# A change to a kernel

A Trainium2 kernel in Tile for eight cores. Each change is traced through the code before it is run; then its result is given, and at the end why.

## The inputs

From the reference program:

~~~python
D_MODEL = 1024
BATCH = 1
SEQ = 512
DEPTH = 1
MIX_WIDTH = D_MODEL
CONV_WIDTH = MIX_WIDTH // 2
CONV_GROUPS = 8
CONV_K = 3
MLSTM_HEADS = 4
MLSTM_V_DIM = (MIX_WIDTH - CONV_WIDTH) // MLSTM_HEADS
MLSTM_QK_DIM = MLSTM_V_DIM // 2
CHUNK = 128
D_FF = 2816
FFN_RESIDUAL_SCALE = 0.5
EPS = 1e-6
NEG_INF = -1e30
IN_SIZES = (CONV_WIDTH, CONV_WIDTH, CONV_WIDTH,
            MLSTM_HEADS * MLSTM_QK_DIM, MLSTM_HEADS * MLSTM_QK_DIM,
            MLSTM_HEADS * MLSTM_V_DIM, MLSTM_HEADS * MLSTM_V_DIM,
            2 * MLSTM_HEADS, 2 * MLSTM_HEADS)
W_IN_COLS = sum(IN_SIZES)
kernel_name = "hybrid_conv_mlstm_macaron_sandwich_encoder"
_drawn_inputs = setup_float32
def setup_float32(seed: int = 0) -> dict:
    key = jax.random.key(0)
    ks = jax.random.split(key, 20)
    H = MLSTM_HEADS
    def nrm(k, shape, scale):
        return jax.random.normal(k, shape, jnp.float32) * scale
    def gain(k, n):
        return 1.0 + 0.05 * jax.random.normal(k, (DEPTH, n), jnp.float32)
    f_bias = jnp.tile(jnp.linspace(3.0, 6.0, H, dtype=jnp.float32), 2)[None, :] + nrm(ks[12], (DEPTH, 2 * H), 0.1)
    return {
        'x': jax.random.normal(ks[0], (BATCH, SEQ, D_MODEL), jnp.float32),
        'norm_ffn1_pre': gain(ks[1], D_MODEL),
        'norm_ffn1_post': gain(ks[2], D_MODEL),
        'w_ffn1_in': nrm(ks[3], (DEPTH, D_MODEL, 2 * D_FF), D_MODEL ** -0.5),
        'w_ffn1_out': nrm(ks[4], (DEPTH, D_FF, D_MODEL), D_FF ** -0.5),
        'norm_mix_pre': gain(ks[5], D_MODEL),
        'norm_mix_post': gain(ks[6], D_MODEL),
        'w_mix_in': nrm(ks[7], (DEPTH, D_MODEL, W_IN_COLS), D_MODEL ** -0.5),
        'conv_w': nrm(ks[8], (DEPTH, CONV_K, CONV_WIDTH), CONV_K ** -0.5),
        'conv_b': nrm(ks[9], (DEPTH, CONV_WIDTH), 0.02),
        'gate_i_bias': nrm(ks[10], (DEPTH, 2 * H), 0.1),
        'gate_f_bias': f_bias,
        'mlstm_norm': gain(ks[11], H * MLSTM_V_DIM),
        'w_mix_out': nrm(ks[13], (DEPTH, MIX_WIDTH, D_MODEL), MIX_WIDTH ** -0.5),
        'norm_ffn2_pre': gain(ks[14], D_MODEL),
        'norm_ffn2_post': gain(ks[15], D_MODEL),
        'w_ffn2_in': nrm(ks[16], (DEPTH, D_MODEL, 2 * D_FF), D_MODEL ** -0.5),
        'w_ffn2_out': nrm(ks[17], (DEPTH, D_FF, D_MODEL), D_FF ** -0.5),
    }
def setup_float32(seed=0):
    import zlib
    import numpy as np
    out = dict(_drawn_inputs(seed))
    spreads = {}
    factors = {'conv_b': 4.499, 'gate_i_bias': 8.0, 'mlstm_norm': 3.206, 'norm_ffn2_post': 3.637}
    for name, (base, spread) in spreads.items():
        noise = np.random.default_rng([zlib.crc32(name.encode()), seed]).standard_normal(out[name].shape)
        drawn = base * np.exp(spread * noise) if base else spread * noise
        out[name] = __import__('jax').numpy.asarray(drawn.astype(out[name].dtype))
    for name, factor in factors.items():
        out[name] = (out[name] * factor).astype(out[name].dtype)
    return out
def setup_inputs():
    return {k: jnp.asarray(v).astype(jnp.bfloat16) for k, v in setup_float32(0).items()}
~~~

## The kernel

This version passes the check below. Parts that the changes do not touch are left out, as marked.

~~~python
from contextlib import contextmanager
import concourse.bass as bass
from concourse import mybir
from concourse.masks import make_identity
BF = mybir.dt.bfloat16
F32 = mybir.dt.float32
I32 = mybir.dt.int32
ALU = mybir.AluOpType
ACT = mybir.ActivationFunctionType
ET = mybir.EngineType
AX = mybir.AxisListType
G8 = [list(range(8))]
EPS = 1e-6
D = 1024
FF = 352
MS = [128, 128, 96]
LNSET = "natural_log_exp_and_others"
SILUSET = "silu_and_others"
DOUBLE = {
    "hT", "sg", "gs", "ur", "pnsq", "pnl", "pnr", "pn_z", "pn_xg", "pn_zg", "rsq", "ur_c", "bg_c", "prsq", "prl", "prr", "pr_g", "pr_xn0", "pr_xn1", "E", "den", "hx", "hh", "hs", "hj",
    "hl", "hr", "yt", "xb", "xf0", "xf1", "cgs", "eo_", "fn_xs", "fn_l", "fn_ss", "fn_r",
}
def input_shard_spec():
    r = ("core_a", "core_b", "hbm")
    return {"w_ffn1_out": (None, r, None), "w_ffn2_out": (None, r, None)}
PARTS = [[(0, 4), (4, 4)], [(0, 4), (4, 2), (6, 2)]]
class K:
    def __init__(self, tc, ins, outs):
        self.tc, self.nc, self.ins, self.out = tc, tc.nc, ins, outs[0]
    def pt(self, tag, shape, dtype=F32):
        return self.psum.tile(shape, dtype, name=f"ps_{tag}", tag=tag, bufs=6 if tag == "big" else 2)
    def wt(self, name, shape, dtype=F32):
        return self.work.tile(shape, dtype, name=name, tag=name, bufs=2 if name in DOUBLE else 1)
    def ct(self, name, shape, dtype=F32):
        return self.const.tile(shape, dtype, name=name)
    def warm(self, n, tag="big", cols=512):
        for _ in range(n):
            p = self.pt(tag, [128, cols])
            self.nc.tensor.matmul(p[:], lhsT=self.onesb[:], rhs=self.wz[:, 0:cols], start=True, stop=True)
    def load_ffn_in(self, name, tile, ks):
        w = self.ins[name]
        for k in ks:
            for gu in range(2):
                src = w[0, 256 * k : 256 * (k + 1), bass.ds(self.pid * FF + gu * 2816, FF)]
                self.nc.sync.dma_start(out=tile[:, 2 * k : 2 * k + 2, gu, :], in_=src.rearrange("(k p) f -> p k f", p=128))
    def load_ffn_out(self, name, tile):
        nc, w = self.nc, self.ins[name]
        nc.sync.dma_start(out=tile[:, 0:2, :], in_=w[0, 0:256, :].rearrange("(k p) f -> p k f", p=128))
        nc.sync.dma_start(out=tile[0:96, 2, :], in_=w[0, 256:352, :])
    def ldx(self, c, hfs):
        for hf in hfs:
            r = 384 - 128 * c if hf else 128 * c
            self.nc.sync.dma_start(out=self.xt[c][hf][:], in_=self.ins["x"][0, r : r + 128, :])
    def load_x(self):
        self.xt = [[self.ct(f"xt{c}{hf}", [128, D], BF) for hf in range(2)] for c in range(2)]
        self.vg = self.ct("vg", [8, 128], BF)
        self.nc.scalar.dma_start(out=self.vg[:], in_=self.ins["norm_ffn1_pre"][0, :].rearrange("(f p) -> f p", p=128))
        self.ldx(0, (0, 1))
    def loads(self):
# ... lines 60 to 85 left out
        wm = ins["w_mix_in"]
        def cols(dst, col, n):
            nc.sync.dma_start(out=dst, in_=wm[0, :, bass.ds(col, n)].rearrange("(k p) f -> p k f", p=128))
        self.wall = self.ct("wall", [128, 8, 260], BF)
# ... lines 90 to 96 left out
        self.wmo = self.ct("wmo", [128, 2, D], BF)
        for j in (1, 2, 0):
            cols(self.wconv[:, :, j, :], h * 128 + 512 * j, 128)
    def loads_late(self):
        nc, h = self.nc, self.h
        nc.vector.memset(self.wo[:, :, 0:1], 0.0)
        nc.vector.memset(self.wmo[:, :, 0:1], 0.0)
        wm = self.ins["w_mix_in"]
        for dst, col in ((self.wo[:], h * 128 + 2560),):
            nc.sync.dma_start(out=dst, in_=wm[0, :, bass.ds(col, 128)].rearrange("(k p) f -> p k f", p=128))
        for j in range(2):
            nc.sync.dma_start(out=self.wmo[:, j, :], in_=self.ins["w_mix_out"][0, bass.ds(h * 128 + 512 * j, 128), :])
    def loads2(self):
        nc = self.nc
        nc.vector.memset(self.w1i[:, :, :, 0:1], 0.0)
        nc.vector.memset(self.w1o[:, :, 0:1], 0.0)
        self.load_ffn_in("w_ffn2_in", self.w1i, range(4))
        self.load_ffn_out("w_ffn2_out", self.w1o)
    def consts(self):
# ... lines 116 to 121 left out
        nc.vector.memset(self.wz[:], 0.0)
        self.eps = self.ct("eps", [128, 1], F32)
        nc.vector.memset(self.eps[:], EPS)
        self.ident = self.ct("ident", [128, 128], F32)
        self.rev = self.ct("rev", [128, 128], F32)
        for t, pat, base, cm in ((self.ident, 1, 0, -1), (self.rev, 1, -127, 1)):
            nc.gpsimd.affine_select(
                out=t[:], in_=self.ones[:], pattern=[[pat, 128]], compare_op=ALU.is_equal, fill=0.0, base=base, channel_multiplier=cm
            )
        self.identb = self.ct("identb", [128, 128], BF)
        nc.vector.tensor_copy(self.identb[:], self.ident[:])
        self.revb = self.ct("revb", [128, 128], BF)
        nc.vector.tensor_copy(self.revb[:], self.rev[:])
    def setup_small(self):
        nc = self.nc
        self.pidv = nc.vector.partition_id()
        self.half = nc.tensor.partition_id() % 2
        pv = self.pt("small", [128, 64], BF)
        nc.tensor.transpose(pv[:], self.vr[:], self.identb[0:64, 0:64])
        self.vec = self.ct("vec", [128, 64], F32)
        nc.vector.tensor_copy(self.vec[:], pv[:])
        nc.vector.tensor_scalar(self.vec[:, 0:8], self.vec[:, 0:8], 0.5, None, ALU.mult)
        nc.vector.tensor_scalar(self.vec[:, 32:40], self.vec[:, 32:40], 0.5, None, ALU.mult)
        self.vec2 = self.ct("vec2", [128, 8], F32)
        nc.vector.tensor_tensor(self.vec2[:], self.vec[:, 16:24], self.vec[:, 24:32], ALU.mult)
        po = self.pt("small", [128, 8, 64], BF)
        for f in range(8):
            nc.tensor.transpose(po[:, f, :], self.xo[:, 128 * f : 128 * f + 128], self.identb[0:64, 0:64])
        self.xT = [self.ct(f"xT0_{c}", [128, 8, 32], F32) for c in range(2)]
        for c in range(2):
            nc.scalar.copy(self.xT[c][:, :, 0:16], po[:, :, 32 * c : 32 * c + 16])
            nc.scalar.copy(self.xT[c][:, :, 16:32], po[:, :, 32 * c + 16 : 32 * c + 32][:, :, ::-1])
    def setup_mixer(self):
        nc = self.nc
        g = nc.gpsimd
        def sel(dst, src, pat, base, cm):
            g.affine_select(out=dst, in_=src, pattern=[[pat, 128]], compare_op=ALU.is_ge, fill=0.0, base=base, channel_multiplier=cm)
        neg1 = self.ct("neg1", [128, 128], BF)
        g.memset(neg1[:], -1.0)
# ... lines 161 to 164 left out
        self.rowm = {}
        for n, src, st, b, cm in (("X", neg1, 1, 0, -1), ("O", self.onesb, -1, -1, 1), ("Y", neg1, 1, -127, 1)):
            t = self.rowm[n] = self.ct("rowm" + n, [128, 2, 128], BF)
            k = 1 if n == "O" else 0
            sel(t[:, k, :], src[:], st, b, cm)
            g.memset(t[:, 1 - k, :], 1.0 if n == "O" else -1.0)
        self.m32 = self.ct("m32", [128, 32], F32)
        m = self.ct("m32_", [128, 32], F32)
        g.tensor_tensor(m[:], self.ident[:, 0:32], self.ident[:, 32:64], ALU.add)
        g.tensor_tensor(m[:], m[:], self.ident[:, 64:96], ALU.add)
        g.tensor_tensor(m[:], m[:], self.ident[:, 96:128], ALU.add)
        g.tensor_copy(self.m32[:, 0:16], m[:, 0:16])
        g.tensor_copy(self.m32[:, 16:32], m[:, 16:32][:, ::-1])
        self.neg = self.ct("neg", [128, 256], F32)
        g.memset(self.neg[:], -3e38)
        self.e0 = self.ct("e0", [128, 1], F32)
        g.memset(self.e0[:], 0.0)
        g.memset(self.e0[0:1, :], 1.0)
        self.lf = self.ct("g_lf", [128, 3, 3], F32)
        g.memset(self.lf[:], 0.0)
        self.u = self.ct("u", [128, 258], BF)
        g.memset(self.u[:, 0:1], 0.0)
        self.v1 = self.ct("v1", [128, 4, 130], BF)
        g.memset(self.v1[:, :, 128:130], 1.0)
    def setup_mixer2(self):
# ... lines 190 to 197 left out
        self.cw = self.ct("cw", [128, 3], F32)
        nc.vector.tensor_copy(self.cw[:, 0:1], self.vec[:, bass.ds(half * 2 + 40, 1)])
        nc.vector.tensor_copy(self.cw[:, 1:2], self.vec[:, 41:42])
        nc.vector.tensor_copy(self.cw[:, 2:3], self.vec[:, bass.ds(42 - half * 2, 1)])
        self.dg = self.ct("dg", [128, 3, 128], BF)
        for i in range(3):
            nc.gpsimd.tensor_scalar(self.dg[:, i, :], self.identb[:], self.cw[:, i : i + 1], None, ALU.mult)
    def rsqrt_act(self, ss, name, n, shape):
        nc = self.nc
        l = self.wt(name + "l", shape)
        nc.scalar.activation(l[:], ss, ACT.Ln, bias=self.eps[:], scale=1.0 / n)
        r = self.wt(name + "r", shape)
        nc.scalar.activation(r[:], l[:], ACT.Exp, scale=-0.5)
        return r
    def g1(self):
        nc = self.nc
        pg = self.pt("small", [128, 8], BF)
        nc.tensor.transpose(pg[:], self.vg[:], self.identb[0:8, 0:8])
        self.g1c = self.ct("g1c", [128, 8], F32)
        nc.vector.tensor_copy(self.g1c[:], pg[:])
# ... lines 218 to 221 left out
        for hf in hfs:
# ... lines 223 to 228 left out
        for hf, f0, n, pt, eng in parts:
# ... lines 230 to 245 left out
        hl = self.wt(f"rs_h{c}", [128, 2, 2], BF)
# ... lines 247 to 250 left out
        for hf in range(2):
# ... lines 252 to 275 left out
    def glu(self, j, pg, pu, hT, rb):
# ... lines 277 to 282 left out
        else:
# ... lines 284 to 288 left out
            nc.vector.tensor_tensor(hT[0:m, j, :], ur[0:m, :], sg[0:m, :], ALU.mult)
    def ffn(self, c, xn, wi, wo, send, kouter=None, rha=False, evac="vsvs", rb=None, pre=0):
        nc = self.nc
        hT = self.wt("hT", [128, 3, 256], BF)
        if kouter is not None:
            ps = [[self.pt("big", [128, 256]) for _ in range(2)] for _ in range(3)]
            def mm(j, gu, k):
                m = MS[j]
                nc.tensor.matmul(
                    ps[j][gu][0:m, :], lhsT=wi[:, k, gu, 128 * j : 128 * j + m], rhs=xn(k), start=k == 0, stop=k == 7
                )
# ... lines 300 to 312 left out
        else:
            for j in range(3):
# ... lines 315 to 325 left out
                yield
        def put(part, f, n, po, eng):
            f -= PARTS[c][part][0]
            if rha:
                src = po.rearrange("p e (s a) -> p e s a", a=32)
                dst = send[part][:, :, 2 * f : 2 * (f + n), :].rearrange("p s (e h) a -> p e s (h a)", h=2)
            else:
                src = po.rearrange("p e (h s a) -> p (e h) s a", h=2, a=16)
                dst = send[part][:, :, 2 * f : 2 * (f + n), :].rearrange("p s f a -> p f s a")
            if eng == "v":
                nc.vector.tensor_copy(dst, src)
            else:
                nc.scalar.copy(dst, src)
        def mms(po, f, step, js):
            for e in range(step):
                for j in js:
                    m = MS[j]
                    nc.tensor.matmul(
                        po[:, e, :],
                        lhsT=wo[0:m, j, 128 * (f + e) : 128 * (f + e) + 128],
                        rhs=hT[0:m, j, :],
                        start=e == 0 and j == 0,
                        stop=e == step - 1 and j == 2,
                    )
# ... lines 350 to 367 left out
    def exchanges(self, dsts):
        with self.tc.collective(replica_groups=G8, shared_outs=dsts, sems=len(dsts)) as cc:
            self.cc, self.sems = cc, list(cc.sems)
            yield
    def exchange(self, parts, **pattern):
        for d, s in parts:
            sem = self.sems.pop(0)
            n = self.cc.remote_dma_broadcast_einops(d, s, remote_sem=sem, **pattern)
            self.cc.wait_inc(sem, n, acquire=[d])
    def a2a(self, recv, send, g=slice(None)):
        self.exchange(
            [(r[:], s[:].rearrange("p s f a -> p s (f a)")) for r, s in zip(recv[g], send[g])], rearrange="R P S F -> S P R F"
        )
    def reduce8(self, c, recv, parts=(0, 1, 2)):
        y = self.pt("small", [128, 8, 32])
        for i, ((f, n), part) in enumerate(zip(PARTS[c], recv)):
            for r in range(8 if i in parts else 0):
                self.nc.tensor.matmul(
                    y[:, f : f + n, :],
                    lhsT=self.identb[:],
                    rhs=part[:, r, :].rearrange("p (f a) -> p f a", a=32),
                    start=r == 0,
                    stop=r == 7,
                )
        return y
    def sum8(self, eng, part, y, name):
        n = part.shape[2]
        a = self.wt(name + "a", [128, 4, n])
        eng.tensor_tensor(a[:], part[:, 0:4, :], part[:, 4:8, :], ALU.add)
        eng.tensor_tensor(a[:, 0:2, :], a[:, 0:2, :], a[:, 2:4, :], ALU.add)
        eng.tensor_tensor(y, a[:, 0, :], a[:, 1, :], ALU.add)
    def reduce8v(self, c, recv):
        self.r8y = self.wt("r8y", [128, 8, 32])
        for (f, n), part in zip(PARTS[c], recv):
            self.sum8(self.nc.vector, part, self.r8y[:, f : f + n, :].rearrange("p f a -> p (f a)"), "r8")
            yield
    def reduce8p(self, c, recv):
        assert len(recv) == 2
        y0 = self.wt("r8z", [128, 4, 32])
        self.sum8(self.nc.gpsimd, recv[0], y0[:].rearrange("p f a -> p (f a)"), "r8")
        y = self.reduce8(c, recv, (1,))
        return y0, y
    def reduce4(self, c, recv):
        y = self.pt("small", [128, 8, 32])
        for g in range(2):
            for hf in range(2):
                for i in range(4):
                    self.nc.tensor.matmul(
                        y[:, 4 * g : 4 * g + 4, 16 * hf : 16 * hf + 16],
                        lhsT=self.identb[:],
                        rhs=recv[g][:, 2 * i + hf, :].rearrange("p (f a) -> p f a", a=16),
                        start=i == 0,
                        stop=i == 3,
                    )
        return y
    def vecb(self, i):
        return self.vec[:, 8 * i : 8 * i + 8].unsqueeze(2).broadcast_to([128, 8, 32])
    def featsum(self, sq):
        ss = self.pt("small", [128, 32])
        for f in range(8):
            self.nc.tensor.matmul(ss[:], lhsT=self.onesb[:], rhs=sq[:, f, :], start=f == 0, stop=f == 7)
        return ss
    def chain_rows(self, c, reduce, recv, gpost, gpre, dst, rows):
        nc = self.nc
        xT = self.xT[c]
        fused = gpost != 0
        if fused:
            xg = self.wt("pn_xg", [128, 8, 32])
            nc.vector.tensor_tensor(xg[:], xT[:], self.vecb(gpre), ALU.mult)
        y = reduce(c, recv)
        sq = self.wt("pnsq", [128, 8, 32], BF)
        z = self.wt("pn_z", [128, 8, 32])
        if isinstance(y, tuple):
            y0, y = y
            nc.gpsimd.tensor_tensor(sq[:, 0:4, :], y0[:], y0[:], ALU.mult)
            nc.gpsimd.tensor_tensor(z[:, 0:4, :], y0[:], self.vecb(gpost)[:, 0:4, :], ALU.mult)
            fs = slice(4, 8)
        else:
            fs = slice(0, 8)
        nc.scalar.activation(sq[:, fs, :], y[:, fs, :], ACT.Square)
        if fused:
            zg = self.wt("pn_zg", [128, 8, 32])
            nc.vector.tensor_tensor(zg[:], y[:], self.vec2[:].unsqueeze(2).broadcast_to([128, 8, 32]), ALU.mult)
        nc.vector.tensor_tensor(z[:, fs, :], y[:, fs, :], self.vecb(gpost)[:, fs, :], ALU.mult)
        yield
        ss = self.featsum(sq)
        r = self.rsqrt_act(ss[:], "pn", D, [128, 32])
        xn = [self.wt(f"pr_xn{g}", [128, 4, 32], BF) for g in range(2)]
        x1 = self.xT[c] = self.ct(f"x1_{c}_{gpost}", [128, 8, 32])
        def make_x1():
            nc.vector.tensor_tensor(z[:], z[:], r[:].unsqueeze(1).broadcast_to([128, 8, 32]), ALU.mult)
            nc.vector.tensor_tensor(x1[:], z[:], xT[:], ALU.add)
        if not fused:
            make_x1()
        for g in range(2):
            fs = slice(4 * g, 4 * g + 4)
            if fused:
                nc.vector.tensor_tensor(zg[:, fs, :], zg[:, fs, :], r[:].unsqueeze(1).broadcast_to([128, 4, 32]), ALU.mult)
                nc.vector.tensor_tensor(xn[g][:], zg[:, fs, :], xg[:, fs, :], ALU.add)
            else:
                gv = self.vec[:, 8 * gpre + 4 * g : 8 * gpre + 4 * g + 4].unsqueeze(2).broadcast_to([128, 4, 32])
                nc.vector.tensor_tensor(xn[g][:], x1[:, fs, :], gv, ALU.mult)
        if fused:
            make_x1()
        elif c == 0:
            yield
        for g in range(2):
            if fused:
                self.exchange([(dst[g], xn[g][:].rearrange("p f a -> p (f a)"))], repeat="R P F -> S P R F")
            else:
                self.exchange([(dst[g], xn[g][:].rearrange("p f (h a) -> p (f h) a", a=16))], repeat="R P F a -> S P F (R a)")
            yield
        sq = self.wt("prsq", [128, 8, 32], BF)
        nc.scalar.activation(sq[:], x1[:], ACT.Square)
        yield
        ss = self.featsum(sq)
        r = self.rsqrt_act(ss[:], "pr", D, [128, 32])
        self.exchange([(rows[:], r[:])], repeat="R P F -> S P R F")
        yield
    def chain(self, c, reduce, recv, gpost, gpre, rsqrt, dst, last=False):
        nc = self.nc
        y = reduce(c, recv)
        sq = self.wt("pnsq", [128, 8, 32], BF)
        nc.scalar.activation(sq[:], y[:], ACT.Square)
        z = self.wt("pn_z", [128, 8, 32])
        nc.vector.tensor_tensor(z[:], y[:], self.vecb(gpost), ALU.mult)
        yield
        ss = self.featsum(sq)
        r = rsqrt(ss[:], "pn", D, [128, 32])
        rb = r[:].unsqueeze(1).broadcast_to([128, 8, 32])
        nc.vector.tensor_tensor(z[:], z[:], rb, ALU.mult)
        if last:
            xb = self.wt("xb", [128, 8, 32], BF)
            nc.vector.tensor_tensor(xb[:, :, 0:16], z[:, :, 0:16], self.xT[c][:, :, 0:16], ALU.add)
            nc.vector.tensor_tensor(xb[:, :, 16:32][:, :, ::-1], z[:, :, 16:32], self.xT[c][:, :, 16:32], ALU.add)
            yield
            pf = self.pt("small", [32, 8, 128], BF)
            for f in range(8):
                nc.tensor.transpose(pf[:, f, :], xb[:, f, :], self.identb[:])
            xf = [self.wt(f"xf{g}", [32, 512], BF) for g in range(2)]
            nc.vector.tensor_copy(xf[0][:], pf[:, 0:4, :].rearrange("p f c -> p (f c)"))
            nc.scalar.copy(xf[1][:], pf[:, 4:8, :].rearrange("p f c -> p (f c)"))
            out = self.out
            self.exchange([(dst[g][:], xf[g][:]) for g in range(2)], repeat="R P F -> S P R F")
            for g in range(2):
                o = out[0, 128 * c : 128 * c + 128, 512 * g : 512 * g + 512].rearrange("(r a) d -> a r d", a=16)
                nc.sync.dma_start(out=o, in_=dst[g][0:16, :, :])
                o = out[0, 384 - 128 * c : 512 - 128 * c, 512 * g : 512 * g + 512].rearrange("(r a) d -> a r d", a=16)
                nc.sync.dma_start(out=o[:, ::-1, :], in_=dst[g][16:32, :, :])
            yield
            return
        x1 = self.ct(f"x1_{c}_{gpost}", [128, 8, 32])
        nc.vector.tensor_tensor(x1[:], z[:], self.xT[c][:], ALU.add)
        self.xT[c] = x1
        yield
        sq = self.wt("prsq", [128, 8, 32], BF)
        nc.scalar.activation(sq[:], x1[:], ACT.Square)
        xg = self.wt("pr_g", [128, 8, 32])
        nc.vector.tensor_tensor(xg[:], x1[:], self.vecb(gpre), ALU.mult)
        yield
        ss = self.featsum(sq)
        r = rsqrt(ss[:], "pr", D, [128, 32])
        xn = [self.wt(f"pr_xn{g}", [128, 4, 32], BF) for g in range(2)]
        for g in range(2):
            nc.vector.tensor_tensor(
                xn[g][:], xg[:, 4 * g : 4 * g + 4, :], r[:].unsqueeze(1).broadcast_to([128, 4, 32]), ALU.mult
            )
        yield
        self.exchange([(dst[g], xn[g][:].rearrange("p f a -> p (f a)")) for g in range(2)], repeat="R P F -> S P R F")
        yield
    def last(self, c, recv, gpost, dst, whole):
        nc = self.nc
        x = self.pt("small", [128, 256], BF)
        y = self.pt("small", [128, 8, 32])
        for f in range(8):
            nc.tensor.transpose(x[32 * (f // 2) : 32 * (f // 2) + 32, 128 * (f % 2) : 128 * (f % 2) + 128], self.xb1[:, f, :], self.identb[:])
        xt = self.wt("la_x", [128, 256])
        nc.vector.tensor_copy(xt[:], x[:])
        self.warm(3)
        for (f, n), part in zip(PARTS[c], recv):
            for r in range(8):
                nc.tensor.matmul(
                    y[:, f : f + n, :], lhsT=self.identb[:], rhs=part[:, r, :].rearrange("p (f a) -> p f a", a=32), start=r == 0, stop=r == 7
                )
        sq = self.wt("pnsq", [128, 8, 32], BF)
        nc.scalar.activation(sq[:], y[:], ACT.Square)
        yg = self.wt("la_y", [128, 8, 32], BF)
        gv = self.vecb(gpost)
        nc.vector.tensor_tensor(yg[:, :, 0:16], y[:, :, 0:16], gv[:, :, 0:16], ALU.mult)
        nc.vector.tensor_tensor(yg[:, :, 16:32][:, :, ::-1], y[:, :, 16:32], gv[:, :, 16:32], ALU.mult)
        self.warm(1)
        ss = self.featsum(sq)
        sc = self.wt("la_s", [128, 1])
        j = self.wt("la_j", [128, 32])
        nc.vector.tensor_tensor_reduce(out=j[:], in0=ss[:], in1=self.m32[:], scale=1.0, scalar=0.0, op0=ALU.mult, op1=ALU.add, accum_out=sc[:])
        r = self.rsqrt_act(sc[:], "la", D, [128, 1])
        t = self.pt("small", [128, 256], BF)
        for f in range(8):
            nc.tensor.transpose(t[32 * (f // 2) : 32 * (f // 2) + 32, 128 * (f % 2) : 128 * (f % 2) + 128], yg[:, f, :], self.identb[:])
        xf = self.wt("la_o", [128, 256], BF)
        nc.vector.scalar_tensor_tensor(xf[:], t[:], r[:], xt[:], ALU.mult, ALU.add)
        self.exchange([(dst[q], xf[32 * q : 32 * q + 32, :]) for q in range(4)], repeat="R P F -> S P R F")
        for q in range(2):
            cs = slice(512 * q, 512 * q + 512)
            o = self.out[0, 128 * c : 128 * c + 128, cs].rearrange("(r a) d -> a r d", a=16)
            nc.sync.dma_start(out=o, in_=whole[q][0:16, :, :])
            o = self.out[0, 384 - 128 * c : 512 - 128 * c, cs].rearrange("(r a) d -> a r d", a=16)
            nc.scalar.dma_start(out=o[:, ::-1, :], in_=whole[q][16:32, :, :])
    def own(self, c, k):
        return self.xm[c][k // 4][:, bass.ds(self.half + 2 * (k % 4), 1), :].rearrange("p h t -> p (h t)")
    def oth(self, c, k):
        return self.xm[c][k // 4][:, bass.ds(2 * (k % 4) + 1 - self.half, 1), :].rearrange("p h t -> p (h t)")
    def rows(self, c, half, ps=slice(None)):
        return self.rw[c][ps, :, bass.ds(half * 16, 16)]
    def mx_vkq(self, c):
        nc = self.nc
        po = self.pt("big", [128, 196])
        pv = self.pt("big", [128, 132])
        p = self.pt("big", [128, 128])
        for ks in (range(4), range(4, 8)):
            for k in ks:
                nc.tensor.matmul(po[:], lhsT=self.oth(c, k), rhs=self.wall[:, k, 64:260], start=k == 0, stop=k == 7)
            yield
            for k in ks:
# ... lines 592 to 599 left out
        dj = self.wt("dj", [128, 128])
        for i, hf in enumerate((half, 1 - half)):
            nc.vector.tensor_tensor_reduce(
                out=s3(dj[:]), in0=self.rows(c, hf), in1=s3(self.ident[:]), scale=1.0, scalar=0.0, op0=ALU.mult, op1=ALU.add, accum_out=rc[:, i : i + 1]
            )
        nc.vector.scalar_tensor_tensor(self.Gt[:, 2 + c, :], po[:, 192:196], rc[:, 1:2], self.gb[:], ALU.mult, ALU.add)
        nc.vector.scalar_tensor_tensor(self.Gt[:, c, :], pv[:, 128:132], rc[:, 0:1], self.gb[:], ALU.mult, ALU.add)
        yield
        nc.vector.tensor_tensor(s3(self.kT[:, c, :]), s3(p[64:128, :]), self.rows(c, half, slice(64, 128)), ALU.mult)
# ... lines 609 to 651 left out
    def mx_conv_taps(self):
        pcv = self.pt("small", [128, 256])
        for i in range(3):
            self.nc.tensor.matmul(pcv[:], lhsT=self.dg[:, i, :], rhs=self.u[:, i : i + 256], start=i == 0, stop=i == 2)
        def evac(t):
            self.nc.vector.scalar_tensor_tensor(
                self.ycT[:, t, :], pcv[:, 128 * t : 128 * t + 128], self.vec[:, 43:44], self.bgs[:, t, :], ALU.add, ALU.mult
            )
        return evac
    def mx_o(self, c):
        nc = self.nc
        p = self.pt("big", [128, 128])
        for k in range(8):
            nc.tensor.matmul(p[:], lhsT=self.own(c, k), rhs=self.wo[:, k, :], start=k == 0, stop=k == 7)
        yield
        so = self.so[:, c, :]
        nc.scalar.activation(so, p[:], ACT.Exp, scale=self.nrc[:, c : c + 1])
        yield
        nc.scalar.activation(so, so, ACT.Ln, bias=1.0)
        yield
        nc.scalar.activation(so, so, ACT.Exp, scale=-1.0)
        yield
    def mixer_alloc(self):
        self.Gt = self.ct("Gt", [128, 4, 4])
        self.rw = [self.ct(f"rw{c}", [128, 8, 32]) for c in range(2)]
        self.rc = [None, None]
        self.nrc = self.ct("nrc", [128, 2])
        self.kO = self.ct("kO", [128, 2, 64])
        self.kT = self.ct("kT", [64, 2, 128], BF)
        self.qT = self.ct("qT", [64, 2, 128], BF)
        self.bgs = self.ct("bgs", [128, 2, 128])
        self.ycT = self.ct("ycT", [128, 2, 128], BF)
        self.so = self.ct("so", [128, 2, 128])
        self.ymT = self.ct("ymT", [128, 2, 128], BF)
    def mixer(self, send):
# ... lines 687 to 715 left out
        def col(t, *ix):
            return t[(slice(None),) + ix].broadcast_to([128, 128])
        def row_i(blocks, d, idm):
            r = self.pt("big", [128, 256])
            for i, b in enumerate(blocks):
                for hl in range(2):
                    nc.tensor.matmul(
                        r[:, 128 * i : 128 * i + 128], lhsT=col(ih, hl, b, slice(d, d + 1)), rhs=idm[:], start=i + hl == 0, stop=False
                    )
            return r
        def row_f(r, n, g, k1, c1, c2):
            m = self.rowm[n]
            for hl in range(2):
                nc.tensor.matmul(
                    r[:, 128 * k1 : 128 * k1 + 128], lhsT=col(lh, hl, g, slice(c1, c1 + 1)), rhs=m[:, 1 if n == "O" else 0, :], start=False, stop=False
                )
            for hl in range(2):
                nc.tensor.matmul(
                    r[:], lhsT=col(lh, hl, g, slice(c2, c2 + 1)), rhs=m[:].rearrange("p k t -> p (k t)"), start=False, stop=hl == 1
                )
# ... lines 736 to 740 left out
        B = self.pt("small", [128, 3, 2])
# ... lines 742 to 744 left out
        for hl in range(2):
# ... lines 746 to 754 left out
        MX = self.wt("MX", [128, 256])
        MY = self.wt("MY", [128, 256])
# ... lines 757 to 767 left out
        Bs = self.wt("g_B", [128, 4])
        def expb(e, src, bias):
            nc.scalar.activation(e, src, ACT.Exp, bias=bias, scale=-1.0)
        EX = self.wt("EX", [128, 3, 128])
        EY = self.wt("EY", [128, 3, 128])
# ... lines 773 to 775 left out
        Sd = self.wt("Sd", [128, 2, 128])
        nc.scalar.copy(Sd[:], stf[:, 0:4:3, :])
        SX = self.wt("SX", [128, 2, 128])
        SY = self.wt("SY", [128, 2, 128])
        for dst, st in ((SX, 1), (SY, -1)):
            nc.gpsimd.affine_select(
                out=dst[:], in_=Sd[:], pattern=[[0, 2], [st, 128]], compare_op=ALU.is_ge, fill=0.0, base=0, channel_multiplier=-st
            )
        expb(EX[:, 2, :], MX[:, 128:256], a[:, 1:2])
        nc.scalar.activation(eo[:], ao[:], ACT.Exp)
        nc.scalar.copy(Bs[:, 0:2], B[:, 0, ::-1])
        nc.scalar.copy(Bs[:, 2:4], B[:, 1, :])
        expb(EY[:, 0, :], MYn[:, 0:128], a[:, 2:3])
        expb(EY[:, 1:3, :].rearrange("p b t -> p (b t)"), MYn, a[:, 3:4])
        expb(fr[:], MYn[0:64, :], Mo[0:64, :])
        mj = self.wt("mj", [128, 2, 128])
        nc.gpsimd.tensor_tensor(
            mj[:], MYn.rearrange("p (c t) -> p c t", c=2), self.ident[:].unsqueeze(1).broadcast_to([128, 2, 128]), ALU.mult
        )
        PX = self.wt("PX", [128, 3, 128], BF)
        PY = self.wt("PY", [128, 3, 128], BF)
        def pmul(P, E, S, off):
            nc.vector.scalar_tensor_tensor(P[:, 0:3:2, :], E[:, 0:3:2, :], 1.0, S[:], ALU.min, ALU.mult)
            nc.vector.scalar_tensor_tensor(P[:, 1, :], E[:, 1, :], 1.0, off, ALU.min, ALU.mult)
        kw = self.wt("kw", [128, 2, 64], BF)
        for c in range(2):
            nc.vector.tensor_scalar(kw[:, c, :], self.kO[:, c, :], eo[:, c : c + 1], None, ALU.mult)
        pmul(PX, EX, SX, stf[:, 1, :])
        pmul(PY, EY, SY, stf[:, 2, :])
        qs = self.wt("qs", [64, 256], BF)
        nc.vector.tensor_tensor(qs[:], self.qT[:].rearrange("p c t -> p (c t)"), fr[:], ALU.mult)
        Mc = self.pt("small", [128, 4, 64])
        for i in range(2):
            nc.tensor.matmul(Mc[:, i, :], lhsT=MX[:, 128 * i : 128 * i + 128], rhs=self.e0[:].broadcast_to([128, 64]), start=True, stop=True)
        next(cm)
        next(cm)
        next(cm)
        C = self.pt("small", [64, 130])
        for c in range(2):
            nc.tensor.matmul(C[:], lhsT=kw[:, c, :], rhs=v1[:, 2 + c, :], start=c == 0, stop=c == 1)
        Cs = self.wt("Cs", [64, 130], BF)
        nc.scalar.copy(Cs[:], C[:])
        for i in range(2):
            nc.tensor.matmul(Mc[:, 2 + i, :], lhsT=mj[:, i, :], rhs=self.ones[:, 0:64], start=True, stop=True)
        em = self.wt("em", [128, 2, 2])
        emf = em[:].rearrange("p d t -> p (d t)")
        nc.vector.tensor_tensor(emf, Mc[:, :, 0], Bs[:], ALU.add)
        nc.scalar.activation(emf, emf, ACT.Exp, scale=-1.0)
        next(cm)
        pns = []
        for t in range(2):
            pn = self.pt("big", [128, 2, 130])
            ts = slice(128 * t, 128 * t + 128)
            xs = [(PX[:, t, :], v1[:, 0, :])]
            ys = [(PY[:, 1 + t, :], v1[:, 1, :]), (qs[:, ts], Cs[:])]
            if t == 0:
                ys.insert(0, (PY[:, 0, :], v1[:, 0, :]))
            else:
                xs.append((PX[:, 2, :], v1[:, 1, :]))
            for d, l in ((0, xs), (1, ys)):
                for i, (lhsT, rhs) in enumerate(l):
                    nc.tensor.matmul(pn[:, d, :], lhsT=lhsT, rhs=rhs, start=i == 0, stop=i == len(l) - 1)
            pns.append(pn)
        T = range(2)
        den = [self.wt("den", [128, 2]) for t in T]
        hx = [self.wt("hx", [128, 128]) for t in T]
        hh = [self.wt("hh", [128, 128]) for t in T]
        hs = [self.wt("hs", [128, 1]) for t in T]
        hj = [self.wt("hj", [128, 128], BF) for t in T]
        yt = [self.wt("yt", [128, 128], BF) for t in T]
        for t in T:
            pn = pns[t]
            nc.vector.tensor_tensor(den[t][:].unsqueeze(2), pn[:, :, 128:129], em[:, :, t : t + 1], ALU.max)
        for t in T:
            dn = den[t][:].unsqueeze(2)
            nc.vector.scalar_tensor_tensor(dn, pns[t][:, :, 128:129], -1.0, dn, ALU.mult, ALU.max)
        for t in T:
            nc.vector.reciprocal(den[t][:], den[t][:])
        nc.scalar.activation(hx[0][:], pns[0][:, 0, 0:128], ACT.Copy, scale=den[0][:, 0:1])
        taps = self.mx_conv_taps()
        po1 = self.mx_o(1)
        next(po1)
        nc.scalar.activation(hx[1][:], pns[1][:, 0, 0:128], ACT.Copy, scale=den[1][:, 0:1])
        taps(0)
        for t in T:
            nc.vector.scalar_tensor_tensor(hh[t][:], pns[t][:, 1, 0:128], den[t][:, 1:2], hx[t][:], ALU.mult, ALU.add)
        nc.vector.tensor_tensor_reduce(
            out=hj[1][:], in0=hh[1][:], in1=hh[1][:], scale=1.0, scalar=0.0, op0=ALU.mult, op1=ALU.add, accum_out=hs[1][:]
        )
        nc.scalar.activation(hj[0][:], hh[0][:], ACT.Square, accum_out=hs[0][:])
        next(po1)
        taps(1)
        hl = [self.wt("hl", [128, 1]) for t in T]
        hr = [self.wt("hr", [128, 1]) for t in T]
        for t in T:
            nc.scalar.activation(hl[t][:], hs[t][:], ACT.Ln, bias=self.eps[:], scale=1.0 / 128)
            next(po1)
            nc.scalar.activation(hr[t][:], hl[t][:], ACT.Exp, scale=-0.5)
        py = [None, None]
        pos = []
        for t in T:
            nc.vector.scalar_tensor_tensor(yt[t][:], hh[t][:], hr[t][:], self.so[:, t, :], ALU.mult, ALU.mult)
            for g in range(2):
                po = self.pt("big", [128, 4, 128])
                for e in range(4):
                    f = 4 * g + e
                    nc.tensor.matmul(po[:, e, :], lhsT=self.wmo[:, 0, 128 * f : 128 * f + 128], rhs=self.ycT[:, t, :], start=e == 0, stop=False)
                pos.append(po)
            if t == 0:
                self.warm(1, "small")
        for t in T:
            py[t] = self.pt("small", [128, 128], BF)
            nc.tensor.transpose(py[t][:], yt[t][:], self.identb[:])
        for t in T:
            nc.vector.tensor_scalar(self.ymT[:, t, :], py[t][:], self.vec[:, 44:45], None, ALU.mult)
        for t in T:
            for g in range(2):
                po = pos[2 * t + g]
                for e in range(4):
                    f = 4 * g + e
                    nc.tensor.matmul(po[:, e, :], lhsT=self.wmo[:, 1, 128 * f : 128 * f + 128], rhs=self.ymT[:, t, :], start=False, stop=e == 3)
                src = po[:].rearrange("p e (s a) -> p e s a", a=16)
                dst = send[t][g][:].rearrange("p s f a -> p f s a")
                nc.vector.tensor_copy(dst[:, 0:2], src[:, 0:2])
                nc.scalar.copy(dst[:, 2:4], src[:, 2:4])
            self.a2a(self.rm[t], send[t])
            self.warm(1, "small")
    def run(self):
        tc, nc = self.tc, self.nc
        with tc.sbuf_pool(name="const", bufs=1) as self.const, tc.sbuf_pool(name="work", bufs=1) as self.work, tc.psum_pool(
            name="psum", bufs=1
        ) as self.psum, tc.manual_schedule(engines={ET.PE, ET.Activation, ET.DVE, ET.Pool, ET.SP}):
            self.body()
    def body(self):
# ... lines 910 to 912 left out
        self.h = self.pid // 2
        self.pidp = nc.gpsimd.partition_id()
        nc.scalar.preload_act_table_set(LNSET)
        self.consts()
# ... lines 917 to 920 left out
        recv = [[self.ct(f"r{c}{f}", [128, 8, 32 * n], BF) for f, n in PARTS[c]] for c in range(2)]
# ... lines 922 to 927 left out
        def drain(g):
            for _ in g:
                pass
        def steps(g, n):
            for _ in range(n):
                next(g)
        rb2 = self.ct("rb2", [128, 8, 32])
        everything = lambda *ts: [t for x in ts for t in (everything(*x) if isinstance(x, list) else [x[:]])]
        with self.exchanges(everything(recv, self.xm, self.rw)):
            self.warm(4)
            self.warm(1, cols=256)
            self.g1()
# ... lines 940 to 1005 left out
        with self.exchanges(everything(self.rm, x2, rb2, recv, fin)):
            self.mixer(sm)
            c0 = self.chain_rows(0, self.reduce4, self.rm[0], 2, 3, x2[0], rb2)
            c1 = self.chain(1, self.reduce4, self.rm[1], 2, 3, self.rsqrt_act, x2[1])
            self.warm(4)
            next(c0)
            self.warm(1)
            next(c0)
            next(c1)
            self.warm(3)
            next(c0)
            next(c1)
            self.warm(2)
            next(c0)
            next(c0)
            def xk(c):
                return lambda k: x2[c][k // 4][:, :, 32 * (k % 4) : 32 * (k % 4) + 32]
            f0 = self.ffn(0, xk(0), self.w1i, self.w1o, send[0], rha=True, rb=rb2[:].rearrange("p r a -> p (r a)"))
            f = self.ffn(1, xk(1), self.w1i, self.w1o, send[1], rha=True, evac="vsss", pre=2)
# ... lines 1025 to 1027 left out
            next(c1)
            self.xb1 = self.ct("xb1", [128, 8, 32], BF)
            nc.gpsimd.tensor_copy(self.xb1[:, :, 0:16], self.xT[1][:, :, 0:16])
            nc.gpsimd.tensor_copy(self.xb1[:, :, 16:32][:, :, ::-1], self.xT[1][:, :, 16:32])
            nc.scalar.preload_act_table_set(SILUSET)
            steps(f0, 5)
            steps(f, 1)
            drain(f0)
            self.a2a(recv[0], send[0])
            red = self.reduce8v(0, recv[0])
            ch = self.chain(0, lambda *_: self.r8y, recv[0], 4, None, self.rsqrt_act, fin[0], last=True)
            steps(f, 1)
            next(red)
            steps(f, 2)
            next(red)
            steps(f, 2)
            nc.scalar.preload_act_table_set(LNSET)
            next(ch)
            steps(f, 1)
            next(ch)
            steps(f, 1)
            self.a2a(recv[1], send[1], slice(0, 1))
            steps(f, 1)
            self.a2a(recv[1], send[1], slice(1, 2))
            steps(f, 1)
            self.a2a(recv[1], send[1], slice(2, 3))
            next(ch)
            self.last(1, recv[1], 4, fin[1], finw[1])
def kernel(tc, ins, outs):
    K(tc, ins, outs).run()
~~~

## The check

Each version is built for the chip and then run in the instruction-level simulator with its race detector on. The run must end, and the outputs must be finite and agree with the reference within bounds. A version can fail by a data race, a semaphore race, a deadlock, NaN or inf, wrong values, a read of memory that it has not written, or a refusal by the build. The simulator fills memory that was never written with NaN and refuses most reads of bytes that still belong to an earlier tile. Tile gives a tile its slot at its first write; tiles of one tag take their slots in the order in which the code first writes them, while other ready work may be reordered; a deadlock over slots is found when the kernel is built. The race detector takes semaphore waits and drains, with what follows from them, as order. Queue order serves between TensorE's matmuls and transposes, except in the row-tile case below; on another engine it does not order a compute instruction's write after an earlier compute instruction's read, whatever the distance. It also counts as data races, when nothing orders them, two engines on one PSUM bank and 32-partition quadrant, reads included; two matmuls from different row tiles of one tiling mode into one bank and quadrant; and two Pool instructions in which different Q7 cores both read or both write the same 16 partitions, the cores being counted from each operand's start partition. A wait on an engine's compute instruction covers its earlier compute instructions. Most reads of SBUF or PSUM bytes last written under another tensor's name are refused, padding included.

## Change 1, to the kernel above

~~~diff
--- before.py
+++ after.py
@@ -142,6 +142,7 @@
         nc.vector.tensor_copy(self.vec[:], pv[:])
         nc.vector.tensor_scalar(self.vec[:, 0:8], self.vec[:, 0:8], 0.5, None, ALU.mult)
         nc.vector.tensor_scalar(self.vec[:, 32:40], self.vec[:, 32:40], 0.5, None, ALU.mult)
+        nc.vector.tensor_scalar(self.vec[:, 44:45], self.vec[:, 44:45], 128.0**0.5, None, ALU.mult)
         self.vec2 = self.ct("vec2", [128, 8], F32)
         nc.vector.tensor_tensor(self.vec2[:], self.vec[:, 16:24], self.vec[:, 24:32], ALU.mult)
         po = self.pt("small", [128, 8, 64], BF)
@@ -173,8 +174,8 @@
         g.tensor_tensor(m[:], self.ident[:, 0:32], self.ident[:, 32:64], ALU.add)
         g.tensor_tensor(m[:], m[:], self.ident[:, 64:96], ALU.add)
         g.tensor_tensor(m[:], m[:], self.ident[:, 96:128], ALU.add)
-        g.tensor_copy(self.m32[:, 0:16], m[:, 0:16])
-        g.tensor_copy(self.m32[:, 16:32], m[:, 16:32][:, ::-1])
+        g.tensor_scalar(self.m32[:, 0:16], m[:, 0:16], 1.0 / D, None, ALU.mult)
+        g.tensor_scalar(self.m32[:, 16:32], m[:, 16:32][:, ::-1], 1.0 / D, None, ALU.mult)
         self.neg = self.ct("neg", [128, 256], F32)
         g.memset(self.neg[:], -3e38)
         self.e0 = self.ct("e0", [128, 1], F32)
@@ -408,18 +409,19 @@
         y = self.reduce8(c, recv, (1,))
         return y0, y
     def reduce4(self, c, recv):
-        y = self.pt("small", [128, 8, 32])
+        ys = [(slice(0, 4), self.pt("small", [128, 4, 32])), (slice(4, 8), self.pt("big", [128, 4, 32]))]
         for g in range(2):
+            y = ys[g][1]
             for hf in range(2):
                 for i in range(4):
                     self.nc.tensor.matmul(
-                        y[:, 4 * g : 4 * g + 4, 16 * hf : 16 * hf + 16],
+                        y[:, :, 16 * hf : 16 * hf + 16],
                         lhsT=self.identb[:],
                         rhs=recv[g][:, 2 * i + hf, :].rearrange("p (f a) -> p f a", a=16),
                         start=i == 0,
                         stop=i == 3,
                     )
-        return y
+        return ys
     def vecb(self, i):
         return self.vec[:, 8 * i : 8 * i + 8].unsqueeze(2).broadcast_to([128, 8, 32])
     def featsum(self, sq):
@@ -441,14 +443,17 @@
             y0, y = y
             nc.gpsimd.tensor_tensor(sq[:, 0:4, :], y0[:], y0[:], ALU.mult)
             nc.gpsimd.tensor_tensor(z[:, 0:4, :], y0[:], self.vecb(gpost)[:, 0:4, :], ALU.mult)
-            fs = slice(4, 8)
+            ys = [(slice(4, 8), y[:, 4:8, :])]
         else:
-            fs = slice(0, 8)
-        nc.scalar.activation(sq[:, fs, :], y[:, fs, :], ACT.Square)
+            ys = y if isinstance(y, list) else [(slice(0, 8), y)]
+        for fs, y in ys:
+            nc.scalar.activation(sq[:, fs, :], y[:], ACT.Square)
         if fused:
             zg = self.wt("pn_zg", [128, 8, 32])
-            nc.vector.tensor_tensor(zg[:], y[:], self.vec2[:].unsqueeze(2).broadcast_to([128, 8, 32]), ALU.mult)
-        nc.vector.tensor_tensor(z[:, fs, :], y[:, fs, :], self.vecb(gpost)[:, fs, :], ALU.mult)
+            for fs, y in ys:
+                nc.vector.tensor_tensor(zg[:, fs, :], y[:], self.vec2[:, fs].unsqueeze(2).broadcast_to([128, fs.stop - fs.start, 32]), ALU.mult)
+        for fs, y in ys:
+            nc.vector.tensor_tensor(z[:, fs, :], y[:], self.vecb(gpost)[:, fs, :], ALU.mult)
         yield
         ss = self.featsum(sq)
         r = self.rsqrt_act(ss[:], "pn", D, [128, 32])
@@ -487,10 +492,13 @@
     def chain(self, c, reduce, recv, gpost, gpre, rsqrt, dst, last=False):
         nc = self.nc
         y = reduce(c, recv)
+        ys = y if isinstance(y, list) else [(slice(0, 8), y)]
         sq = self.wt("pnsq", [128, 8, 32], BF)
-        nc.scalar.activation(sq[:], y[:], ACT.Square)
         z = self.wt("pn_z", [128, 8, 32])
-        nc.vector.tensor_tensor(z[:], y[:], self.vecb(gpost), ALU.mult)
+        for fs, y in ys:
+            nc.scalar.activation(sq[:, fs, :], y[:], ACT.Square)
+        for fs, y in ys:
+            nc.vector.tensor_tensor(z[:, fs, :], y[:], self.vecb(gpost)[:, fs, :], ALU.mult)
         yield
         ss = self.featsum(sq)
         r = rsqrt(ss[:], "pn", D, [128, 32])
@@ -535,37 +543,46 @@
         yield
         self.exchange([(dst[g], xn[g][:].rearrange("p f a -> p (f a)")) for g in range(2)], repeat="R P F -> S P R F")
         yield
-    def last(self, c, recv, gpost, dst, whole):
+    def last_x(self):
         nc = self.nc
         x = self.pt("small", [128, 256], BF)
-        y = self.pt("small", [128, 8, 32])
         for f in range(8):
             nc.tensor.transpose(x[32 * (f // 2) : 32 * (f // 2) + 32, 128 * (f % 2) : 128 * (f % 2) + 128], self.xb1[:, f, :], self.identb[:])
-        xt = self.wt("la_x", [128, 256])
-        nc.vector.tensor_copy(xt[:], x[:])
+        self.lx = self.wt("la_x", [128, 256])
+        nc.vector.tensor_copy(self.lx[:], x[:])
+    def last(self, c, recv, gpost, dst, whole):
+        nc = self.nc
         self.warm(3)
+        ys = [(slice(0, 6), self.pt("small", [128, 6, 32])), (slice(6, 8), self.pt("big", [128, 2, 32]))]
+        sq = self.wt("pnsq", [128, 8, 32], BF)
+        yg = self.wt("la_y", [128, 8, 32], BF)
+        gv = self.vecb(gpost)
         for (f, n), part in zip(PARTS[c], recv):
+            fs, y = ys[f == 6]
             for r in range(8):
                 nc.tensor.matmul(
-                    y[:, f : f + n, :], lhsT=self.identb[:], rhs=part[:, r, :].rearrange("p (f a) -> p f a", a=32), start=r == 0, stop=r == 7
+                    y[:, f - fs.start : f - fs.start + n, :],
+                    lhsT=self.identb[:],
+                    rhs=part[:, r, :].rearrange("p (f a) -> p f a", a=32),
+                    start=r == 0,
+                    stop=r == 7,
                 )
-        sq = self.wt("pnsq", [128, 8, 32], BF)
-        nc.scalar.activation(sq[:], y[:], ACT.Square)
-        yg = self.wt("la_y", [128, 8, 32], BF)
-        gv = self.vecb(gpost)
-        nc.vector.tensor_tensor(yg[:, :, 0:16], y[:, :, 0:16], gv[:, :, 0:16], ALU.mult)
-        nc.vector.tensor_tensor(yg[:, :, 16:32][:, :, ::-1], y[:, :, 16:32], gv[:, :, 16:32], ALU.mult)
-        self.warm(1)
+        for fs, y in ys:
+            nc.scalar.activation(sq[:, fs, :], y[:], ACT.Square)
+        for fs, y in ys:
+            nc.vector.tensor_tensor(yg[:, fs, 0:16], y[:, :, 0:16], gv[:, fs, 0:16], ALU.mult)
+            nc.vector.tensor_tensor(yg[:, fs, 16:32][:, :, ::-1], y[:, :, 16:32], gv[:, fs, 16:32], ALU.mult)
         ss = self.featsum(sq)
         sc = self.wt("la_s", [128, 1])
         j = self.wt("la_j", [128, 32])
         nc.vector.tensor_tensor_reduce(out=j[:], in0=ss[:], in1=self.m32[:], scale=1.0, scalar=0.0, op0=ALU.mult, op1=ALU.add, accum_out=sc[:])
-        r = self.rsqrt_act(sc[:], "la", D, [128, 1])
+        r = self.wt("la_r", [128, 1])
+        nc.gpsimd.tensor_scalar(r[:], sc[:], EPS, -0.5, ALU.add, ALU.pow)
         t = self.pt("small", [128, 256], BF)
         for f in range(8):
             nc.tensor.transpose(t[32 * (f // 2) : 32 * (f // 2) + 32, 128 * (f % 2) : 128 * (f % 2) + 128], yg[:, f, :], self.identb[:])
         xf = self.wt("la_o", [128, 256], BF)
-        nc.vector.scalar_tensor_tensor(xf[:], t[:], r[:], xt[:], ALU.mult, ALU.add)
+        nc.vector.scalar_tensor_tensor(xf[:], t[:], r[:], self.lx[:], ALU.mult, ALU.add)
         self.exchange([(dst[q], xf[32 * q : 32 * q + 32, :]) for q in range(4)], repeat="R P F -> S P R F")
         for q in range(2):
             cs = slice(512 * q, 512 * q + 512)
@@ -865,12 +882,11 @@
         nc.scalar.activation(hj[0][:], hh[0][:], ACT.Square, accum_out=hs[0][:])
         next(po1)
         taps(1)
-        hl = [self.wt("hl", [128, 1]) for t in T]
         hr = [self.wt("hr", [128, 1]) for t in T]
         for t in T:
-            nc.scalar.activation(hl[t][:], hs[t][:], ACT.Ln, bias=self.eps[:], scale=1.0 / 128)
-            next(po1)
-            nc.scalar.activation(hr[t][:], hl[t][:], ACT.Exp, scale=-0.5)
+            nc.gpsimd.tensor_scalar(hr[t][:], hs[t][:], 128 * EPS, -0.5, ALU.add, ALU.pow)
+        next(po1)
+        next(po1)
         py = [None, None]
         pos = []
         for t in T:
@@ -878,7 +894,7 @@
             for g in range(2):
                 po = self.pt("big", [128, 4, 128])
                 for e in range(4):
-                    f = 4 * g + e
+                    f = 4 * (e // 2) + 2 * g + e % 2
                     nc.tensor.matmul(po[:, e, :], lhsT=self.wmo[:, 0, 128 * f : 128 * f + 128], rhs=self.ycT[:, t, :], start=e == 0, stop=False)
                 pos.append(po)
             if t == 0:
@@ -890,14 +906,17 @@
             nc.vector.tensor_scalar(self.ymT[:, t, :], py[t][:], self.vec[:, 44:45], None, ALU.mult)
         for t in T:
             for g in range(2):
-                po = pos[2 * t + g]
-                for e in range(4):
-                    f = 4 * g + e
-                    nc.tensor.matmul(po[:, e, :], lhsT=self.wmo[:, 1, 128 * f : 128 * f + 128], rhs=self.ymT[:, t, :], start=False, stop=e == 3)
-                src = po[:].rearrange("p e (s a) -> p e s a", a=16)
                 dst = send[t][g][:].rearrange("p s f a -> p f s a")
-                nc.vector.tensor_copy(dst[:, 0:2], src[:, 0:2])
-                nc.scalar.copy(dst[:, 2:4], src[:, 2:4])
+                for b in range(2):
+                    po = pos[2 * t + b]
+                    for e in (2 * g, 2 * g + 1):
+                        f = 4 * g + 2 * b + e % 2
+                        nc.tensor.matmul(po[:, e, :], lhsT=self.wmo[:, 1, 128 * f : 128 * f + 128], rhs=self.ymT[:, t, :], start=False, stop=e == 3)
+                    src = po[:, 2 * g : 2 * g + 2, :].rearrange("p e (s a) -> p e s a", a=16)
+                    if b == 0:
+                        nc.vector.tensor_copy(dst[:, 0:2], src)
+                    else:
+                        nc.scalar.copy(dst[:, 2:4], src)
             self.a2a(self.rm[t], send[t])
             self.warm(1, "small")
     def run(self):
@@ -1037,6 +1056,7 @@
             red = self.reduce8v(0, recv[0])
             ch = self.chain(0, lambda *_: self.r8y, recv[0], 4, None, self.rsqrt_act, fin[0], last=True)
             steps(f, 1)
+            self.last_x()
             next(red)
             steps(f, 2)
             next(red)
~~~

### Trace

1. Hunks in diff order.
   - `setup_small`: one DVE `tensor_scalar` scales `vec[:, 44:45]` by 128**0.5.
   - `setup_mixer`: the two `m32` copies become Pool `tensor_scalar` by `1.0 / D`.
   - `reduce4`: one "small" tile [128, 8, 32] becomes a "small" and a "big" tile, each [128, 4, 32]; it returns a list.
   - `chain_rows`, `chain`: loops over (slice, tile) pairs.
   - `last_x`: the transposes of `xb1` and the `la_x` copy move out of `last` and are called earlier in `body`.
   - `last`: `y` is split 6 + 2 over "small" and "big"; one `warm` goes; `rsqrt_act` becomes a Pool add and pow into `la_r`.
   - `mixer`: tag "hl" goes, `hr` comes from Pool pow; features are spread differently over the `pos` banks; evacuation is per half bank.

2. Scale of the head norm. Before: (hs/128 + EPS)^-0.5. Now `hr` = (hs + 128·EPS)^-0.5, which is the old value divided by sqrt(128). `vec[:, 44:45]` carries sqrt(128), and it is multiplied in at `self.ymT[:, t, :], py[t][:], self.vec[:, 44:45]`. Is column 44 used elsewhere? Printed readers take 0:8 to 32:40, 40 or 42 by `half`, 41, 43 and 44. `vecb` is called with at most 4, ending at column 39. The scaling follows the copy that writes `vec`, on the same engine, and Tile orders the overlap. `yt` in bf16 only shifts by a factor of about 11, so relative precision holds. The product is unchanged.

3. Scale of the last norm. `m32` now holds 1/1024 on the mask, an exact power of two. `sc` = sum/1024, and `r` = (sc + EPS)^-0.5, equal to the old Ln/Exp with `scale=1.0 / n`. The only printed reader of `m32` is in `last`; lines are left out of other functions, so no other reader can be named. Each half of `m32` is still written, columns 0:16 and reversed 16:32, from `m`, by the same engine over all 128 partitions.

4. Legality of the Pool operands. `hs` and `sc` come from `self.wt`, hence SBUF, as do `hr` and `la_r`; Pool touches no PSUM. All start at partition 0 and span 128, so each Q7 core keeps its own 16 partitions across neighbouring Pool instructions; no core pair shares partitions. `hs[1]` is written by DVE `accum_out`, `hs[0]` by ACT `accum_out`; Tile supplies both waits. The Trainium skill does not list which ALU ops Pool accepts; the printed lines show no refusal of `ALU.pow`, so this remains a residual risk only.

5. The generator `po1`. `mx_o` yields four times: after the matmuls, Exp, Ln, Exp. Calls now are one after `taps = ...`, one after the Square, then two consecutive. Four in total, with no StopIteration, and `so[:, 1]` is finished before `yt[1]` reads it. `hl` had no other reader in `mixer`. `hr` has two buffers and two tiles.

6. Feature map in `mixer`. First pass, bank g, slot e: f = 4(e//2) + 2g + e%2. Bank 0 holds 0, 1, 4, 5; bank 1 holds 2, 3, 6, 7. Second pass with g, b: e = 2g, 2g+1 and f = 4g + 2b + e%2. For g=0, b=0: e=0,1, f=0,1. For g=0, b=1: e=0,1 in bank 1, f=2,3. For g=1, b=1: e=2,3, f=6,7. Each slot gets the same f in both passes. `send[t][g]` holds features 4g to 4g+3; b=0 writes `dst[:, 0:2]`, local 0 and 1, and b=1 writes `dst[:, 2:4]`. Src is [128, 2, 8, 16] after the rearrange, the same shape as the destination. Values agree.

7. Does a half-bank read break the accumulation? Each `po` is 4·128·4 = 2048 bytes, one bank. The only start is `start=e == 0` in the first pass; the other slots find cleared bits and overwrite, setting them. The second pass has start=False everywhere, so g=1 adds onto e=2,3 whose bits remain set; DVE and ACT reads do not alter bits. The reads at g=0 occur before the matmul with `stop=e == 3`. The Trainium skill's PSUM page states that `last_mm` behaves as 0x0 and that hardware allows a synchronised read of a partial sum mid-group; here the sums of e=0,1 are complete.

8. Could the bank collide: DVE reads e=0,1 of bank 0 while PE writes e=2,3 for g=1? The bytes are disjoint, yet bank and quadrants match. Both are accesses of one tile, `pos[2t]`, and Tile serializes same-bank accesses of two engines within a tensor. The same covers ACT on `pos[2t+1]`. A deadlock is not formed: the reads precede the g=1 matmuls in code order and depend only on g=0 matmuls.

9. `reduce4`. For g=0, y is "small": hf=0, four matmuls at columns 0:16, then hf=1 with start at i=0, which clears bits over the whole bank; the hf=0 group is finished and its data stay. For g=1, the "big" tile repeats this. `recv[g][:, 2i + hf]` is unchanged. All 256 columns per half are written: 4 × 32 each. Readers: `ACT.Square`, then `zg`, then `z` per tile, each with its own bank; Tile orders ACT and DVE reads of the same tile. `vec2[:, fs]` broadcasts to [128, 4, 32], matching `zg[:, fs, :]`.

10. Other callers of the loops. Tuple result: `ys = [(slice(4, 8), y[:, 4:8, :])]`, with the 0:4 part on Pool as before. Single tile: slice(0, 8), including `r8y`; `y[:]` is legal on both. `y` and `fs` are rebound in the loops, but the later code sets `fs` anew and does not read `y`.

11. Slots for "big" (6) and "small" (2). In `next(c0)`, the new big tile's readers ACT and DVE come within the same step, before the next `warm(1)`. `c1` likewise, ahead of `warm(3)` or the later `warm(2)`. Mixer `pos` tiles are all read by the end of `mixer`. So no slot waits for a reader issued later. In `last`, order is warm ×3, y small, y big, `ss`, `t`; the third of the smalls waits on readers of `y`, issued earlier.

12. `last_x` earlier: `xb1` is written by two Pool copies before `steps(f0, 5)`, covering 0:16 and 16:32 of all eight features. Its "small" tile is written by eight transposes over all four quadrants, two 128-column halves each, and read at once by `la_x`. Could unfinished `f` hold both small slots? Part of `ffn` is left out; `next(ch)` already takes small tiles for `ss` and `pf` between steps of `f`, so small slots circulate there. `self.lx` keeps its one "la_x" buffer until the final `scalar_tensor_tensor`.

13. `last` loops. PARTS[1]: f=0 writes y0[:, 0:4], f=4 writes y0[:, 4:6], f=6 gives `ys[True]` and writes y1[:, 0:2]. The start at f=4 clears bits of a finished group only. `sq` and `yg` receive slices 0:6 and 6:8, all eight features, with columns 16:32 of `yg` reversed as before. Removing `warm(1)` removes no reader and no wait that anything needs.

14. Semaphores: each exchange keeps its place and its count, so `self.sems` pops in the same order as before.

15. Forecast: no fault found. The riskiest access is PE writing e=2,3 of a `pos` bank after the half-bank evacuation; `po = pos[2 * t + b]` makes it one tile, which Tile serializes. Residual risks are Pool pow and unseen `ffn` slots. A pass is expected.

Verdict before the run: it passes the check (chance of passing: 83 in 100).

### Result

The version was refused by the build.

~~~text
AssertionError: tensor_scalar on nc.gpsimd: op0=add and op1=pow must each be one of bypass, add, subtract, mult, max, min, is_equal, is_gt, is_ge, is_le, is_lt, the Pool engine's TENSOR_SCALAR op set (neuron-cc: NCC_IXCG966 "Instruction engine check failed (Pool)"; a bit-vector op pair is a Vector-engine-only form there, NCC_IBIR766). not_equal and the bit-vector ops run on nc.vector.tensor_scalar; divide, pow, mod and abs_max on neither engine's tensor_scalar
~~~

## Why change 1 failed

Another version passed the same check. Against the failing version (the hunks that bear on the fault; 4 others are left out):

~~~diff
--- before.py
+++ after.py
@@ -142,7 +142,6 @@
         nc.vector.tensor_copy(self.vec[:], pv[:])
         nc.vector.tensor_scalar(self.vec[:, 0:8], self.vec[:, 0:8], 0.5, None, ALU.mult)
         nc.vector.tensor_scalar(self.vec[:, 32:40], self.vec[:, 32:40], 0.5, None, ALU.mult)
-        nc.vector.tensor_scalar(self.vec[:, 44:45], self.vec[:, 44:45], 128.0**0.5, None, ALU.mult)
         self.vec2 = self.ct("vec2", [128, 8], F32)
         nc.vector.tensor_tensor(self.vec2[:], self.vec[:, 16:24], self.vec[:, 24:32], ALU.mult)
         po = self.pt("small", [128, 8, 64], BF)
@@ -174,8 +173,8 @@
         g.tensor_tensor(m[:], self.ident[:, 0:32], self.ident[:, 32:64], ALU.add)
         g.tensor_tensor(m[:], m[:], self.ident[:, 64:96], ALU.add)
         g.tensor_tensor(m[:], m[:], self.ident[:, 96:128], ALU.add)
-        g.tensor_scalar(self.m32[:, 0:16], m[:, 0:16], 1.0 / D, None, ALU.mult)
-        g.tensor_scalar(self.m32[:, 16:32], m[:, 16:32][:, ::-1], 1.0 / D, None, ALU.mult)
+        g.tensor_copy(self.m32[:, 0:16], m[:, 0:16])
+        g.tensor_copy(self.m32[:, 16:32], m[:, 16:32][:, ::-1])
         self.neg = self.ct("neg", [128, 256], F32)
         g.memset(self.neg[:], -3e38)
         self.e0 = self.ct("e0", [128, 1], F32)
@@ -576,8 +575,7 @@
         sc = self.wt("la_s", [128, 1])
         j = self.wt("la_j", [128, 32])
         nc.vector.tensor_tensor_reduce(out=j[:], in0=ss[:], in1=self.m32[:], scale=1.0, scalar=0.0, op0=ALU.mult, op1=ALU.add, accum_out=sc[:])
-        r = self.wt("la_r", [128, 1])
-        nc.gpsimd.tensor_scalar(r[:], sc[:], EPS, -0.5, ALU.add, ALU.pow)
+        r = self.rsqrt_act(sc[:], "la", D, [128, 1])
         t = self.pt("small", [128, 256], BF)
         for f in range(8):
             nc.tensor.transpose(t[32 * (f // 2) : 32 * (f // 2) + 32, 128 * (f % 2) : 128 * (f % 2) + 128], yg[:, f, :], self.identb[:])
@@ -880,13 +881,13 @@
             out=hj[1][:], in0=hh[1][:], in1=hh[1][:], scale=1.0, scalar=0.0, op0=ALU.mult, op1=ALU.add, accum_out=hs[1][:]
         )
         nc.scalar.activation(hj[0][:], hh[0][:], ACT.Square, accum_out=hs[0][:])
-        next(po1)
         taps(1)
+        hl = [self.wt("hl", [128, 1]) for t in T]
         hr = [self.wt("hr", [128, 1]) for t in T]
         for t in T:
-            nc.gpsimd.tensor_scalar(hr[t][:], hs[t][:], 128 * EPS, -0.5, ALU.add, ALU.pow)
-        next(po1)
-        next(po1)
+            nc.scalar.activation(hl[t][:], hs[t][:], ACT.Ln, bias=self.eps[:], scale=1.0 / 128)
+        for t in T:
+            nc.scalar.activation(hr[t][:], hl[t][:], ACT.Exp, scale=-0.5)
         py = [None, None]
         pos = []
         for t in T:
~~~

Change 1 replaces the activation pair by one Pool instruction in two places: `nc.gpsimd.tensor_scalar(hr[t][:], hs[t][:], 128 * EPS, -0.5, ALU.add, ALU.pow)` in `mixer`, and `nc.gpsimd.tensor_scalar(r[:], sc[:], EPS, -0.5, ALU.add, ALU.pow)` in `last`.

The deciding rule comes from the message: each op of a Pool `tensor_scalar` must be one of bypass, add, subtract, mult, max, min and five comparisons. `ALU.add` is listed and `ALU.pow` is not, and the message adds that `pow` runs on neither engine's `tensor_scalar`. The message names no line. Both sites carry that op pair, but `body` calls `self.mixer(sm)` before `self.last(1, recv[1], 4, fin[1], finw[1])`, so the `hr` line is likely the one met.

The repair removes both lines and restores `rsqrt_act` in `last` and Ln then Exp for `hr`. This cures the refusal, since no `pow` remains. The factors that the `pow` form needed go with it: `128.0**0.5` on column 44 and `1.0 / D` in `m32`. The `1.0 / D` lines were not themselves refused forms: the passing kernel issues `nc.gpsimd.tensor_scalar(self.dg[:, i, :], ..., None, ALU.mult)`, and mult and bypass are on the list.

On a chip. The build refuses this version, so no program exists and nothing reaches a chip.

The trace in hindsight. Step 4 went wrong. It checked the memory, the start partitions and the cores of the new Pool instructions, then left `ALU.pow` as "a residual risk only" because the printed lines showed no refusal. That treats silence as permission.

The printed code gave warning: every Pool `tensor_scalar`, `tensor_tensor` or `affine_select` printed from the passing kernel uses add, mult or a comparison, and every printed reciprocal root goes through `ACT.Ln` and `ACT.Exp`. `ALU.pow` was the only ALU op in the change with no precedent in the printed code, and it stood at two sites, both certain to be built. Step 15 then put the `pos` banks ahead of it as the riskiest access, although step 8 had closed the bank collision there by Tile's serialization.

Steps 2 and 3 are right on the scale arithmetic, but they bear on values that no run reached. Two smaller slips did not decide the result. Step 9 says that all 256 columns per half are written, but each new tile of `reduce4` has 4 × 32 = 128 columns; 256 is the total over both tiles. Step 12 says that `next(ch)` takes `ss` and `pf` between steps of `f`; `ss` is taken there, but `pf` is taken by the third `next(ch)`, after the last printed `steps(f, 1)`.

The trace named no fault. No printed hunk of the repair undoes the split tiles of `reduce4`, `chain` and `last`, or the early `last_x`; 4 hunks are left out, so the print does not show whether all of them stand unchanged.

To carry over. When a change moves arithmetic to another engine's `tensor_scalar`, check each ALU op against the set that engine takes. In a Pool `tensor_scalar` `pow` is refused, and by the message it is refused in the Vector engine's `tensor_scalar` too.
